# A change to a kernel

A Trainium2 kernel in raw Bass. Each change is traced through the code before it is run; then its result is given, and at the end why.

## The inputs

From the reference program:

~~~python
D_MODEL = 2048
BATCH = 1
SEQ = 512
DEPTH = 1
DEC_BATCH = 8
DEC_SEQ = 8
PAST_LEN = 2048
PAGE_SIZE = 128
D_CONV = D_MODEL // 2
CONV_GROUPS = 8
CONV_W = 31
HEAD_DIM = 128
N_HEADS = (D_MODEL // 2) // HEAD_DIM
N_KV_HEADS = 2
D_ATTN = N_HEADS * HEAD_DIM
D_MIX = D_CONV + D_ATTN
KV_W = N_KV_HEADS * HEAD_DIM
N_IDX_HEADS = 16
IDX_DIM = 64
TOPK_MAX = 256
Q_BLOCK = 128
ROPE_THETA = 10000.0
D_FF = 5632
FFN_CONV_W = 3
EPS = 1e-6
IN_SIZES = [D_CONV, D_CONV, D_ATTN, KV_W, KV_W, N_IDX_HEADS * IDX_DIM, IDX_DIM, N_IDX_HEADS]
IN_SPLITS = [sum(IN_SIZES[:i + 1]) for i in range(len(IN_SIZES) - 1)]
N_IN = sum(IN_SIZES)
kernel_name = 'hymba_conformer_dsa_convffn_step'
_drawn_inputs = setup_inputs
def setup_inputs(seed: int = 0) -> dict:
    key = jax.random.key(seed)
    ks = jax.random.split(key, 32)
    f32 = jnp.float32
    nrm = lambda k, shp, s: jax.random.normal(k, shp, f32) * s
    n_pages = PAST_LEN // PAGE_SIZE
    n_used = DEC_BATCH * n_pages
    n_pool = n_used + max(1, n_used // 4)
    page_table = jax.random.permutation(ks[0], n_pool)[:n_used].reshape(DEC_BATCH, n_pages).astype(jnp.int32)
    D = D_MODEL
    return {
        'x_prompt': nrm(ks[1], (BATCH, SEQ, D), 1.0),
        'x_sample': nrm(ks[2], (DEC_BATCH, DEC_SEQ, D), 1.0),
        'cache_k': nrm(ks[3], (DEPTH, n_pool, PAGE_SIZE, N_KV_HEADS, HEAD_DIM), 1.0),
        'cache_v': nrm(ks[4], (DEPTH, n_pool, PAGE_SIZE, N_KV_HEADS, HEAD_DIM), 1.0),
        'cache_kidx': nrm(ks[5], (DEPTH, n_pool, PAGE_SIZE, IDX_DIM), 1.0),
        'state_conv': nrm(ks[6], (DEPTH, DEC_BATCH, CONV_W - 1, D_CONV), 0.5),
        'state_ffn': nrm(ks[7], (DEPTH, DEC_BATCH, FFN_CONV_W - 1, 2 * D_FF), 1.0),
        'page_table': page_table,
        'c_prompt': nrm(ks[8], (BATCH, D), 1.0),
        'c_sample': nrm(ks[9], (DEC_BATCH, D), 1.0),
        'norm1': 1.0 + nrm(ks[10], (DEPTH, D), 0.02),
        'w_ada': nrm(ks[11], (DEPTH, D, 6 * D), 0.5 * D ** -0.5),
        'b_ada': nrm(ks[12], (DEPTH, 6 * D), 0.02),
        'w_in': nrm(ks[13], (DEPTH, D, N_IN), D ** -0.5),
        'g_q': 1.0 + nrm(ks[14], (DEPTH, HEAD_DIM), 0.02),
        'g_k': 1.0 + nrm(ks[15], (DEPTH, HEAD_DIM), 0.02),
        'w_dw_a': nrm(ks[16], (DEPTH, CONV_W, D_CONV), CONV_W ** -0.5),
        'b_dw_a': nrm(ks[17], (DEPTH, D_CONV), 0.02),
        'gn_g': 1.0 + nrm(ks[18], (DEPTH, D_CONV), 0.02),
        'gn_b': nrm(ks[19], (DEPTH, D_CONV), 0.02),
        'g_o': 1.0 + nrm(ks[20], (DEPTH, HEAD_DIM), 0.02),
        'w_out': nrm(ks[21], (DEPTH, D_MIX, D), D_MIX ** -0.5),
        'norm2': 1.0 + nrm(ks[22], (DEPTH, D), 0.02),
        'w_up': nrm(ks[23], (DEPTH, D, 2 * D_FF), D ** -0.5),
        'w_dw_f': nrm(ks[24], (DEPTH, FFN_CONV_W, 2 * D_FF), FFN_CONV_W ** -0.5),
        'b_dw_f': nrm(ks[25], (DEPTH, 2 * D_FF), 0.02),
        'w_down': nrm(ks[26], (DEPTH, D_FF, D), D_FF ** -0.5),
    }
def setup_inputs(seed=0):
    import zlib
    import numpy as np
    out = dict(_drawn_inputs(seed))
    spreads = {}
    factors = {'g_q': 8.0,
     'g_k': 2.809,
     'b_dw_a': 8.0,
     'gn_g': 38.73,
     'gn_b': 37.044,
     'g_o': 27.162,
     'norm2': 7.809,
     'b_dw_f': 8.0}
    for name, (base, spread) in spreads.items():
        noise = np.random.default_rng([zlib.crc32(name.encode()), seed]).standard_normal(out[name].shape)
        drawn = base * np.exp(spread * noise) if base else spread * noise
        out[name] = __import__('jax').numpy.asarray(drawn.astype(out[name].dtype))
    for name, factor in factors.items():
        out[name] = (out[name] * factor).astype(out[name].dtype)
    return out
~~~

## The kernel

This version passes the check below. Parts that the changes do not touch are left out, as marked.

~~~python
import numpy as np
import concourse.bass as bass
from concourse import mybir
from contextlib import ExitStack
F32 = mybir.dt.float32
F32R = mybir.dt.float32r
BF16 = mybir.dt.bfloat16
I32 = mybir.dt.int32
ACT = mybir.ActivationFunctionType
ALU = mybir.AluOpType
AX = mybir.AxisListType
D, SEQ, DB, DS = 2048, 512, 8, 8
NS = DB * DS
T = SEQ + NS
TH = T // 2
KT = D // 128
PAGES, PG = 16, 128
PAST = PAGES * PG
POOL = 160
HD, NH, NKV = 128, 8, 2
NIH, IDXD = 16, 64
DFF = 5632
FT = DFF // 128
CW = 31
NC = 9
# ... lines 26 to 28 left out
NEW = PAST + DS
PADK = PAST + NS
K_PROMPT, K_DEC = 128, 256
# ... lines 32 to 38 stand in the diff
U_QKV = U_MIX + 8 * 12
U_ADB = U_QKV + 12 * 2
U_OUT = U_ADB + 8 * 8
U_FFN = U_OUT + 16 * 2
ADA1, ADA2, ADA3 = 64, 64, 64
def const_table():
    cols, parts, at = {}, [], 0
# ... lines 46 to 52 left out
    def rot(d, n):
        r = np.zeros((n, n), np.float32)
        for m in range(n):
            lo = m % d < d // 2
# ... lines 57 to 70 left out
    scale = IDXD ** -0.5 * NIH ** -0.5
# ... lines 72 to 97 left out
class Tally:
    def __init__(self, base, i=0, per=0):
        self.base, self.i, self.per = base, i, per
        self.whole = ADA1 if base < U_QKV else ADA1 + ADA2 if base < U_ADB else ADA1 + ADA2 + ADA3
        self.whole_per = 8 if U_MIX <= base < U_QKV else 0
    def slot(self, k, n):
        assert self.per % n == 0
        return (self.base + k) % n
    def turn(self, k, n):
        return (self.base + k) // n + self.i * (self.per // n)
    def index(self, k):
        return self.base - self.whole + k + self.i * (self.per - self.whole_per)
class Chain:
    def __init__(self, eng, sem):
        self.eng, self.sem, self.n, self.sym, self.held = eng, sem, 0, 0, 0
# ... lines 113 to 118 left out
    def hold(self, ins):
        self.raise_(ins)
        self.held = self.n
    def catch(self):
        self.eng.wait_ge(self.sem, self.held + self.sym)
    def enter(self, i, start, per):
        self.start_n, self.per = self.n, per
        self.sym = (i - start) * per
    def leave(self, turns):
        assert self.n - self.start_n == self.per, ("raises a turn", self.n - self.start_n, self.per)
        self.n = self.start_n + turns * self.per
        self.sym = 0
def layer_program(nc, x_prompt, x_sample, cache_k, cache_v, cache_kidx, state_conv, state_ffn, page_table,
# ... lines 132 to 134 left out
    V, A, G = nc.vector, nc.scalar, nc.gpsimd
    mm, tr = nc.tensor.matmul, nc.tensor.transpose
    ctx = ExitStack()
    with ctx:
        def sb(name, shape, dt=F32):
            return ctx.enter_context(nc.sbuf_tensor(name, shape, dt))
        def at(offset, name, shape, dt=F32):
            with ExitStack() as inner:
                if offset:
                    inner.enter_context(nc.sbuf_tensor(f"below_{name}", [128, offset // 4], F32))
                return inner.enter_context(nc.sbuf_tensor(name, shape, dt))
        def sem(name):
            return ctx.enter_context(nc.semaphore(name))
        ident_t = sb("ident", [128, 128])
        ident = ident_t[:, :]
# ... lines 150 to 154 left out
        vT = sb("vT", [128, 8, 128])
# ... lines 156 to 163 left out
        tmp = sb("tmp", [128, 2, T])
        sq = sb("sq", [128, 2, T])
# ... lines 166 to 172 stand in the diff
        b8 = sb("b8", [NS, 8])
        small = sb("small", [128, 8, 8])
        ptab = sb("ptab", [1, DB * PAGES], I32)
        Osb = tmp[:, :, :].rearrange("p a b -> p (a b)")[:, 0:1024]
        TB = T * 4
        XB = KT * TB
        XH = at(0, "XH", [128, KT, T], F32R)
        XL = at(XB, "XL", [128, KT, T], F32R)
        o_c = 2 * XB
        n_small = cols["small"][1]
        cst = at(o_c, "cst", [128, n_small])
        o_tab = o_c + -(-n_small * 4 // 32) * 32
# ... lines 185 to 188 left out
        o_w = -(-(o_sc + 6144 + NEW * 4) // 32) * 32
# ... lines 190 to 193 left out
        xT = at(o_w, "xT", [128, KT, T])
# ... lines 195 to 222 left out
        PTd = at(o_tab + PADK * 4, "PTd", [128, PAGES + 1, NS])
        Pm = at(65536, "Pm", [128, 2, 512])
# ... lines 225 to 239 stand in the diff
        def pair(n, rows=128):
            return ps_all[0:rows, n:n + 2, 0:TH]
# ... lines 242 to 245 left out
        def cc(name, rows=128):
# ... lines 247 to 250 left out
        B_DWA, GN_G, GN_B, G_Q, G_K, G_O = 32, 40, 48, 56, 57, 58
# ... lines 252 to 257 left out
        s_hi, s_lo, s_used, s_au = sem("s_hi"), sem("s_lo"), sem("s_used"), sem("s_au")
# ... lines 259 to 263 left out
        s_sq, s_ssq, s_sqr = sem("s_sq"), sem("s_ssq"), sem("s_sqr")
# ... lines 265 to 287 left out
        s_dq, s_dy = sem("s_dq"), sem("s_dy")
        s_dos, s_dosq = sem("s_dos"), sem("s_dosq")
        s_x2 = [sem(f"s_xb{n}") for n in range(2)]
        s_x2t, s_x2e = sem("s_x2t"), sem("s_x2e")
# ... lines 292 to 302 stand in the diff
        def rows(ap, tiles):
            return ap.rearrange("(k p) n -> p k n", k=tiles)
# ... lines 305 to 322 left out
        def _(sp):
            def taken(n):
                sp.wait_ge(s_lo, n + 1)
            def multiplied(n):
                sp.wait_ge(s_au, n + 1)
            def weight(u, k, src, width):
                sp.dma_start(raw[:, u.slot(k, 4), :].rearrange("p (k n) -> p k n", n=width), src)\
                    .then_inc(s_raw[u.slot(k, 4)], 16)
            def chunk(u, k, mat, col, width=128, before=None):
                for h in range(2):
                    if before:
                        before(h)
                    else:
                        taken(u.index(k + h) - 4)
                    s = u.slot(k + h, 4)
                    sp.dma_start(raw[:, s, 0:8 * width].rearrange("p (k n) -> p k n", n=width),
                                 rows(mat[h * 1024:h * 1024 + 1024, bass.ds(col, width)], 8)).then_inc(s_raw[s], 16)
# ... lines 340 to 416 left out
            sp.wait_ge(s_doe, DB)
            for n in range(5):
                w(sp, s_x2t, 4 * (n - 1))
                src = x_prompt[0, n * 128:n * 128 + 128, :] if n < 4 else x_sample.rearrange("b t d -> (b t) d")
                sp.dma_start(xN2[0:128 if n < 4 else NS, n % 2, :], src).then_inc(s_x2[n % 2], 16)
            for c in range(2):
                chunk(Tally(U_OUT), 2 * c, wout, 128 * c, before=lambda h: multiplied(ADA1 + ADA2 + ADA3 - 4 + 2 * c + h))
# ... lines 424 to 486 stand in the diff
            G.memset(csT[:, :, NC:], 0.0).then_inc(s_ready, 1)
            def lo(u, k, n, width=1024):
                for m in range(k, k + n):
                    pool.wait_ge(s_hi, u.index(m) + 1)
                    G.tensor_tensor(wlo[:, u.slot(m, 2), 0:width], raw[:, u.slot(m, 4), 0:width],
                                    whi[:, u.slot(m, 2), 0:width].bitcast(F32), ALU.subtract).then_inc(s_lo, 1)
# ... lines 493 to 499 left out
            with pool.Fori(0, 8) as i:
                lo(Tally(U_MIX, i, 12), 0, 4)
                pool.wait_ge(s_ae, i + 1)
                pool.dma_start(nconv_s[0, :, 22:30, bass.ds(i * 128, 128)], cvs[:, 0, :]).then_inc(s_ao, 16)
                pool.dma_start(nconv_p[0, 0, :, bass.ds(i * 128, 128)], cvs[0:30, 1, :]).then_inc(s_ao, 16)
            with pool.Fori(0, 6) as i:
                lo(Tally(U_QKV, i, 4), 0, 4)
            pool.wait_ge(s_used, Tally(U_OUT).index(0) + 2)
            for b in range(DB):
                w(pool, s_dv, b - 1)
# ... lines 510 to 519 stand in the diff
            a = cols["ident"][0]
            act.dma_start(ident, consts[:, a:a + 128]).then_inc(s_cst, 16)
# ... lines 522 to 535 left out
            for n in range(5):
                src = x_prompt[0, n * 128:n * 128 + 128, :] if n < 4 else x_sample.rearrange("b t d -> (b t) d")
# ... lines 538 to 545 left out
            def hi(u, k, n=1, width=1024):
                for m in range(k, k + n):
                    act.wait_ge(s_raw[u.slot(m, 4)], (u.turn(m, 4) + 1) * 16)
                    act.wait_ge(s_used, u.index(m) + 1)
                    A.activation(whi[:, u.slot(m, 2), 0:width], raw[:, u.slot(m, 4), 0:width], ACT.Copy)\
                        .then_inc(s_hi, 1)
# ... lines 552 to 655 left out
            for u in range(34):
# ... lines 657 to 664 left out
                S = (u // 8 + 1) * 128
# ... lines 666 to 681 left out
            act.wait_ge(s_doe, DB)
            for k in range(KT):
                src = convT[:, k, :] if k < 8 else qT[:, k - 8, :]
                A.activation(XH[:, k, :], src, ACT.Copy).then_inc(s_mh, 1)
            hi(Tally(U_OUT), 0, 4)
# ... lines 687 to 755 stand in the diff
            def unit(u, m, dst, k0, first, last, width=128, kts=8, nn=0, stride=None, opH=None, opL=None, inc=True,
                     operand_from=None):
                stride = stride or width
                s = u.slot(m, 2)
                for k in range(kts):
                    if operand_from is not None:
                        pe.wait_ge(s_X, operand_from + k0 + k + 1)
# ... lines 763 to 774 left out
            def gemm(u, k, slot, rows_=128, operand_from=None):
                for m in range(2):
                    pe.wait_ge(s_lo, u.index(k + m) + 1)
                    unit(u, k + m, pair(2 * slot, rows_), m * 8, m == 0, m == 1, width=rows_, opH=XHt, opL=XLt,
                         operand_from=operand_from)
# ... lines 780 to 1076 left out
            def d_logits(b):
                pe.wait_ge(s_kte, 8 * b + 8)
                for ch in range(5):
                    S = 512 if ch < 4 else NS
# ... lines 1081 to 1140 left out
            def sum_x1(k, slot):
                pe.wait_ge(s_sq, k + (KT + 1))
                for t in range(2):
                    ins = mm(bank(6 + t, 128, 0, TH), ones[:, :], sq[:, slot, t * TH:t * TH + TH],
                             start=isinstance(k, int) and k == 0, stop=isinstance(k, int) and k == KT - 1)
                ins.then_inc(s_ssq, 1)
# ... lines 1147 to 1219 stand in the diff
            dve.wait_ge(s_cst, 48)
            V.tensor_copy(identB[:, :], ident)
# ... lines 1222 to 1226 left out
            for n, r in enumerate([59, 96, 88, 128, 120, 88, 88, 88]):
                if n % 4 == 0:
                    dve.wait_ge(s_vTt, n // 4 + 1)
                last = V.tensor_copy(vT[:, n, 0:r], bank(7 if n < 4 else 6, 128, n % 4 * 128, n % 4 * 128 + r))
                if n % 4 == 3:
                    last.then_inc(s_vTe, 1)
# ... lines 1233 to 1243 stand in the diff
            def modulation(norm, sc):
                link(STT(modA[:, :, :], adaT[:, sc:sc + KT, :], 1.0, norm().unsqueeze(2).to_broadcast([128, KT, NC]),
                         ALU.add, ALU.mult))
            def operand(n0, sh, scaled):
                at0 = n0 * 2 * KT
                for k in range(KT + 1):
                    if scaled and k % 4 == 0 and k < KT:
# ... lines 1251 to 1257 stand in the diff
                        TS(t[:, 0:SEQ], src[:, 0:SEQ], modA[:, k, 0:1], adaT[:, sh + k, 0:1], ALU.mult, ALU.add)
                        link(TT(by8(t[:, SEQ:T]), by8(src[:, SEQ:T]), modA[:, k, 1:].unsqueeze(2).to_broadcast([128, DB, DS]),
# ... lines 1260 to 1269 left out
            for k in range(KT):
                last = TT(xT[:, k, :], xT[:, k, :], rstd[:, :], ALU.mult)
# ... lines 1272 to 1321 left out
            for n in range(48):
                j, h = n // 16, n % 16
                S = (j + 2) * 128
# ... lines 1325 to 1487 left out
            for s in range(32 + 4):
# ... lines 1489 to 1492 left out
                if 0 <= s - 1 < 32:
                    u = s - 1
                    S = (u // 8 + 1) * 128
# ... lines 1496 to 1550 left out
            for k in range(KT):
                src = convT[:, k, :] if k < 8 else qT[:, k - 8, :]
                dve.wait_ge(s_mh, k + 1)
# ... lines 1554 to 1566 stand in the diff
                link.catch()
                TT(row[:, SEQ:T], row[:, SEQ:T], yS[:, :], ALU.add).then_inc(s_out, 1)
                dve.wait_ge(s_out, done)
            with dve.Fori(0, 8) as i:
                link.enter(i, 0, 2)
                for c in range(2):
                    dve.wait_ge(s_used, Tally(U_OUT, i, 4).index(2 * c + 1) + 3)
                    residual(2 * i + c, c, 32, 2 * i + (c + 1), s_x1)
                link.leave(8)
            dve.wait_ge(s_x1, 16)
            modulation(n2, 64)
# ... lines 1578 to 1658 stand in the diff
_OUTS = [(1, SEQ, D), (DB, DS, D), (1, 1, SEQ, NKV, HD), (1, 1, SEQ, NKV, HD), (1, 1, SEQ, IDXD), (1, 1, CW - 1, D // 2),
         (1, 1, 2, 2 * DFF), (1, DB, DS, NKV, HD), (1, DB, DS, NKV, HD), (1, DB, DS, IDXD), (1, DB, CW - 1, D // 2),
# ... lines 1661 to 1676 left out
~~~

## The check

Each version is built for the chip and then run in the instruction-level simulator with its race detector on. The run must end, and the outputs must be finite and agree with the reference within bounds. A version can fail by a data race, a semaphore race, a deadlock, NaN or inf, wrong values, a read of memory that it has not written, or a refusal by the build. The simulator fills memory that was never written with NaN and refuses most reads of bytes that still belong to an earlier tile. The race detector takes semaphore waits and drains, with what follows from them, as order. Queue order serves between TensorE's matmuls and transposes, except in the row-tile case below; on another engine it does not order a compute instruction's write after an earlier compute instruction's read, whatever the distance. It also counts as data races, when nothing orders them, two engines on one PSUM bank and 32-partition quadrant, reads included; two matmuls from different row tiles of one tiling mode into one bank and quadrant; and two Pool instructions in which different Q7 cores both read or both write the same 16 partitions, the cores being counted from each operand's start partition. A wait on an engine's compute instruction covers its earlier compute instructions. Most reads of SBUF or PSUM bytes last written under another tensor's name are refused, padding included.

## Change 1, to the kernel above

~~~diff
--- before.py
+++ after.py
@@ -32,7 +32,8 @@
 OUTSIDE, TAKEN, TAKEN_LIM, BLOCKED = -1e38, -3e38, -2e38, -1e30
 SCORE_BANKS = (4, 6, 7)
 KID = 8
-NG, GT = 22, 2
+NG, GT = 11, 4
+SN_T = 11
 U_ADA = 0
 U_IDX = U_ADA + 8 * 8
 U_MIX = U_IDX + 9 * 2
@@ -166,7 +167,6 @@
         stage = sb("stage", [128, 512])
         rotG = sb("rotG", [128, 2, 128])
         yS = sb("yS", [128, NS])
-        uS = sb("uS", [128, 2, 2 * DB])
         kS = sb("kS", [NS, 128])
         dum = sb("dum", [128, 1])
         mx8 = sb("mx8", [128, 4, 8])
@@ -225,15 +225,21 @@
         PTs = at(65536 + 4096, "PTs", [128, 2, 512])
         qD = at(o_tab + PADK * 4 + 8192, "qD", [128, DB, NH, DS])
         xN2 = at(o_tab, "xN2", [128, 2, D])
-        gH = at(o_c, "gH", [128, 2, GT, T], F32R)
-        gL = at(o_c + 2 * GT * TB, "gL", [128, 2, GT, T], F32R)
-        o_f = o_w + KT * TB
+        o_x = o_w + 576
+        x1T = at(o_x, "x1T", [128, KT, T])
+        gH = at(o_c, "gH", [128, GT + 1, T], F32R)
+        gL = at(o_c + (GT + 1) * TB, "gL", [128, GT + 1, T], F32R)
+        o_f = o_x + KT * TB
         up = at(o_f, "up", [128, 2, 2 + SEQ])
         us = at(o_f + 4128, "us", [128, 2, DB, 2 + DS])
-        o_g = o_c + 4 * GT * TB
-        sN = at(o_g, "sN", [16, 2, GT * 128])
-        sF = at(o_g + 2048, "sF", [128, 2 * GT, 16])
-        fo = at(o_f + 4800, "fo", [16, 2, 2, GT * 128])
+        sF = at(o_f + 4800, "sF", [128, FT * 2, 2 * DB])
+        uS = at(o_f + 10432, "uS", [128, 2, 2 * GT, 2 * DB])
+        uP = at(o_f + 11456, "uP", [128, 2, 2 * GT, 2])
+        foS = at(o_f + 11584, "foS", [128, 2, 128])
+        foP = at(o_f + 12608, "foP", [4 * GT, 2, 128])
+        sN = at(o_tab, "sN", [128, SN_T * 128])
+        yst = [tmp[:, 0, 0:512], tmp[:, 1, 0:512], sq[:, 0, 0:512], sq[:, 1, 0:512]]
+        yss = stage[0:NS, :].rearrange("p (a c) -> p a c", c=128)
         ps_all = ctx.enter_context(nc.psum_tensor("ps", [128, 8, 512], F32))
         def bank(n, rows=128, c0=0, c1=512):
             return ps_all[0:rows, n, c0:c1]
@@ -292,11 +298,17 @@
         s_mh = sem("s_mh")
         s_x1 = sem("s_x1")
         s_sn, s_snt, s_sne = sem("s_sn"), sem("s_snt"), sem("s_sne")
-        s_g1, s_gl, s_gt, s_g, s_gh = sem("s_g1"), sem("s_gl"), sem("s_gt"), sem("s_g"), sem("s_gh")
-        s_uv, s_fot, s_foe, s_foo = sem("s_uv"), sem("s_fot"), sem("s_foe"), sem("s_foo")
-        s_yt, s_ye, s_yo = sem("s_yt"), sem("s_ye"), [sem("s_yo0"), sem("s_yo1")]
+        s_gl, s_gt, s_g, s_gh = sem("s_gl"), sem("s_gt"), sem("s_g"), sem("s_gh")
+        s_uv, s_t0, s_c3 = sem("s_uv"), sem("s_t0"), sem("s_c3")
+        s_up0 = sem("s_up0")
+        s_fot, s_foe, s_foo = sem("s_fot"), sem("s_foe"), [sem("s_foo0"), sem("s_foo1")]
+        s_yt, s_ye, s_yo = sem("s_yt"), sem("s_ye"), [sem(f"s_yo{n}") for n in range(4)]
         s_end = sem("s_end")
         block = ctx.enter_context(nc.Block())
+        def slot_of(par, j):
+            return j if j else GT * par
+        def by8(ap):
+            return ap.rearrange("p (b t) -> p b t", t=DS)
         def w(eng, s, v):
             if not isinstance(v, int) or v > 0:
                 eng.wait_ge(s, v)
@@ -424,63 +436,59 @@
             with sp.Fori(1, 8) as i:
                 for c in range(2):
                     chunk(Tally(U_OUT, i, 4), 2 * c, wout, i * 256 + 128 * c)
-            def up_units(u, k, g, q):
-                j, v = q // 2, q % 2
-                chunk(u, k, wup, g * (GT * 128) + (v * DFF + j * 128))
-            def state_load(g):
-                w(sp, s_snt, g)
+            def up_units(u, k, g, j, rows_of=None):
                 for v in range(2):
-                    sp.dma_start(sN[:, v, :], state_ffn[0].rearrange("b r c -> (b r) c")
-                                 [:, bass.ds(g * (GT * 128) + v * DFF, GT * 128)]).then_inc(s_sn, 16)
+                    def before(h):
+                        taken(u.index(k + 2 * v + h) - 4)
+                        if rows_of is not None and h + v == 0:
+                            rows_ready(rows_of)
+                    chunk(u, k + 2 * v, wup, g * (GT * 128) + (v * DFF + j * 128), before=before)
+            def down_unit(u, k, g, m):
+                taken(u.index(k) - 4)
+                weight(u, k, rows(wdn[bass.ds(g * (GT * 128), GT * 128), m * 256:m * 256 + 256], GT), 256)
             def rows_ready(g):
-                sp.wait_ge(s_foe, 2 * g + 2)
-            def down_unit(u, k, g, m, rows_of=None):
-                taken(u.index(k) - 4)
-                if rows_of is not None:
-                    rows_ready(rows_of)
-                weight(u, k, rows(wdn[bass.ds(g * (GT * 128), GT * 128), m * 512:m * 512 + 512], GT), 512)
-            def ffn_out(g):
+                sp.wait_ge(s_foe, g + 1)
+            def ffn_out(g, par):
                 for v in range(2):
                     cs = bass.ds(g * (GT * 128) + v * DFF, GT * 128)
-                    sp.dma_start(nffn_p[0, 0, :, cs], fo[0:2, 0, v, :]).then_inc(s_foo, 16)
-                    sp.dma_start(nffn_s[0].rearrange("b r c -> (b r) c")[:, cs], fo[:, 1, v, :]).then_inc(s_foo, 16)
-            for q in range(2):
-                up_units(Tally(U_FFN), 2 * q, 0, q)
-            sp.wait_ge(s_x1, KT)
-            state_load(0)
-            for q in range(2, 4):
-                up_units(Tally(U_FFN), 2 * q, 0, q)
-            def group(u, g):
-                state_load(g)
-                for q in range(4):
-                    up_units(u, 3 * q, g, q)
-                    down_unit(u, 3 * q + 2, g - 1, q, rows_of=g - 1 if q == 1 else None)
-                    if q == 1:
-                        ffn_out(g - 1)
-            with sp.Fori(0, 10) as r:
-                group(Tally(U_FFN + 8, r, 24), 2 * r + 1)
-                group(Tally(U_FFN + 20, r, 24), 2 * r + 2)
-            group(Tally(U_FFN + 8 + 240), 21)
-            for m in range(4):
-                down_unit(Tally(U_FFN + 8 + 252), m, 21, m)
-            rows_ready(21)
-            ffn_out(21)
-            for n in range(20):
-                tt, q = n // 4, n % 4
+                    sp.dma_start(nffn_s[0].rearrange("b r c -> (b r) c")[:, cs].rearrange("r (j c) -> j r c", c=128),
+                                 foS[64 * v:64 * v + 64, par, :]).then_inc(s_foo[par], 16)
+                    sp.dma_start(nffn_p[0, 0, :, cs].rearrange("r (j c) -> j r c", c=128),
+                                 foP[8 * v:8 * v + 8, par, :]).then_inc(s_foo[par], 16)
+            for h in range(8):
+                sp.dma_start(sN[16 * h:16 * h + 16, :], state_ffn[0].rearrange("b r c -> (b r) c")
+                             [:, h * SN_T * 128:(h + 1) * SN_T * 128]).then_inc(s_sn, 16)
+            for j in range(GT):
+                up_units(Tally(U_FFN), 4 * j, 0, j)
+            def group(u, g, par):
+                up_units(u, 0, g + 1, 0)
+                for m in range(8):
+                    down_unit(u, 4 + m, g, m)
+                up_units(u, 12, g + 1, 1)
+                up_units(u, 16, g + 1, 2, rows_of=g)
+                ffn_out(g, par)
+                up_units(u, 20, g + 1, 3)
+            with sp.Fori(0, 5) as r:
+                group(Tally(U_FFN + 16, r, 48), 2 * r, 0)
+                group(Tally(U_FFN + 40, r, 48), 2 * r + 1, 1)
+            for m in range(8):
+                down_unit(Tally(U_FFN + 256), m, 10, m)
+            rows_ready(10)
+            ffn_out(10, 0)
+            for n in range(KT):
                 sp.wait_ge(s_ye, n + 1)
-                if tt < 4:
-                    sp.dma_start(y_p[0, tt * 128:tt * 128 + 128, q * 512:q * 512 + 512], tmp[:, n % 2, 0:512])\
-                        .then_inc(s_yo[n % 2], 16)
-                else:
-                    sp.dma_start(y_s.rearrange("b t d -> (b t) d")[:, q * 512:q * 512 + 512], tmp[0:NS, n % 2, 0:512])\
-                        .then_inc(s_yo[n % 2], 16)
+                cs = slice(n * 128, n * 128 + 128)
+                sp.dma_start(y_p[0, :, cs].rearrange("(t p) c -> p t c", p=128),
+                             yst[n % 4].rearrange("p (t c) -> p t c", c=128)).then_inc(s_yo[n % 4], 16)
+                sp.dma_start(y_s.rearrange("b t d -> (b t) d")[:, cs], yss[:, n % 4, :]).then_inc(s_yo[n % 4], 16)
             sp.wait_ge(s_end, 16)
             sp.wait_ge(s_kio, 32)
             sp.wait_ge(s_ao, 8 * 32)
             sp.wait_ge(s_vo, 4 * 32)
-            sp.wait_ge(s_foo, NG * 64)
-            for n in range(2):
-                sp.wait_ge(s_yo[n], 160)
+            sp.wait_ge(s_foo[0], 6 * 64)
+            sp.wait_ge(s_foo[1], 5 * 64)
+            for n in range(4):
+                sp.wait_ge(s_yo[n], 4 * 32)
         @block.gpsimd
         def _(pool):
             G.memset(ones[:, :], 1.0).then_inc(s_ready, 1)
@@ -510,10 +518,10 @@
                 pages_of(pool, lambda k: Vp[:, b % 2, k, :], cache_v, b, 0, PAGES, s_vp[b % 2])
             with pool.Fori(0, 8) as i:
                 lo(Tally(U_OUT, i, 4), 0, 4)
-            lo(Tally(U_FFN), 0, 8)
-            with pool.Fori(0, 21) as i:
-                lo(Tally(U_FFN + 8, i, 12), 0, 12)
-            lo(Tally(U_FFN + 8 + 252), 0, 4)
+            with pool.Fori(0, 2) as i:
+                lo(Tally(U_FFN, i, 8), 0, 8)
+            with pool.Fori(0, 31) as i:
+                lo(Tally(U_FFN + 16, i, 8), 0, 8)
         @block.scalar
         def _(act):
             act.dma_start(cst[:, :], consts[:, 0:n_small]).then_inc(s_cst, 16)
@@ -687,69 +695,122 @@
             def square_x1(k, slot):
                 act.wait_ge(s_x1, k + 1)
                 act.wait_ge(s_ssq, k + (KT - 1))
-                A.activation(sq[:, slot, :], xT[:, bass.ds(k, 1), :].rearrange("p a t -> p (a t)"), ACT.Square).then_inc(s_sq, 1)
+                A.activation(sq[:, slot, :], x1T[:, bass.ds(k, 1), :].rearrange("p a t -> p (a t)"), ACT.Square).then_inc(s_sq, 1)
             with act.Fori(1, 8) as i:
                 for c in range(2):
                     hi(Tally(U_OUT, i, 4), 2 * c, 2)
                     square_x1(2 * i + (c - 2), c)
+            for half in range(2):
+                act.wait_ge(s_snt, half + 1)
+                if half == 0:
+                    A.activation(sF[:, :, :].rearrange("p (h i) r -> p i h r", i=SN_T)[:, 0:8],
+                                 ps_all[:, 4:6, :].rearrange("p a (i h r) -> p (a i) h r", h=8, r=16), ACT.Copy).then_inc(s_sne, 1)
+                else:
+                    A.activation(sF[:, :, :].rearrange("p (h i) r -> p i h r", i=SN_T)[:, 8:11],
+                                 bank(4, 128, 0, 384).rearrange("p (i h r) -> p i h r", h=8, r=16), ACT.Copy).then_inc(s_sne, 1)
             square_x1(KT - 2, 0)
             square_x1(KT - 1, 1)
             act.wait_ge(s_ssq, 2 * KT)
             A.activation(halves(rstd[:, :]), pair(6), ACT.Sqrt, bias=eps[:, 0:1], scale=1.0 / D).then_inc(s_sqr, 1)
             hi(Tally(U_FFN), 0, 2)
             operand_hi(1)
-            def fo_rows(g, j):
-                act.wait_ge(s_fot, 2 * g + j + 1)
-                if j == 0:
-                    w(act, s_foo, 64 * g)
-                for v in range(2):
-                    A.activation(fo[0:2, 0, v, j * 128:j * 128 + 128], bank(5, 2, v * 256, v * 256 + 128), ACT.Copy)
-                    last = A.activation(fo[0:16, 1, v, j * 128:j * 128 + 128], bank(5, 16, v * 256 + 128, v * 256 + 256),
-                                        ACT.Copy)
-                last.then_inc(s_foe, 1)
+            def up_evac(u, k, g, j, v):
+                e = 8 * g + 2 * j + v
+                ch = g * GT + (j + v * FT)
+                act.wait_ge(s_used, u.index(k) + 3)
+                w(act, s_c3, e - 1)
+                s_ = by8(bank(2 * v + 1, 128, SEQ - TH, TH))
+                A.activation(up[:, v, 2:2 + TH], bank(2 * v, 128, 0, TH), ACT.Copy)
+                A.activation(up[:, v, 2 + TH:], bank(2 * v + 1, 128, 0, SEQ - TH), ACT.Copy)
+                A.activation(us[:, v, :, 2:], s_, ACT.Copy)
+                A.activation(us[:, v, :, 0:2], sF[:, bass.ds(ch, 1), :].rearrange("p a (b r) -> p (a b) r", r=2), ACT.Copy)\
+                    .then_inc(s_uv, 1)
+                act.wait_ge(s_uv, e + 1)
+                if v == 1:
+                    w(act, s_gt, 4 * g + j)
+                bias, tap = vT[:, 2, bass.ds(ch, 1)], vT[:, 5, bass.ds(ch, 1)]
+                A.activation(tmp[:, v, 0:SEQ], up[:, v, 0:SEQ], ACT.Identity, bias=bias, scale=tap)
+                A.activation(by8(tmp[:, v, SEQ:T]), us[:, v, :, 0:DS], ACT.Identity, bias=bias, scale=tap).then_inc(s_t0, 1)
             def silu_gate(g, j):
-                act.wait_ge(s_g1, 2 * g + j + 1)
+                e = 8 * g + 2 * j
+                act.wait_ge(s_c3, e + 1)
+                w(act, s_gh, 4 * g + j)
                 A.activation(sq[:, 0, :], tmp[:, 0, :], ACT.Silu).then_inc(s_gl, 1)
-            def g_hi(g, j, par):
-                act.wait_ge(s_gt, 2 * g + j + 1)
-                A.activation(gH[:, par, j, :], sq[:, 1, :], ACT.Copy).then_inc(s_gh, 1)
-            def group_end(g, par):
-                fo_rows(g, 1)
-                g_hi(g, 1, par)
-            def group(u, g, par, down=True):
-                n = 3 if down else 2
-                if down:
-                    hi(u, 0, 2)
-                    group_end(g - 1, 1 - par)
-                    hi(u, 2, 1)
-                hi(u, n, 2)
-                silu_gate(g, 0)
-                if down:
-                    hi(u, 5, 1)
-                hi(u, 2 * n, 2)
-                fo_rows(g, 0)
-                g_hi(g, 0, par)
-                if down:
-                    hi(u, 8, 1)
-                hi(u, 3 * n, 2)
-                silu_gate(g, 1)
-                if down:
-                    hi(u, 11, 1)
-            group(Tally(U_FFN), 0, 0, down=False)
-            with act.Fori(0, 10) as r:
-                group(Tally(U_FFN + 8, r, 24), 2 * r + 1, 1)
-                group(Tally(U_FFN + 20, r, 24), 2 * r + 2, 0)
-            group(Tally(U_FFN + 8 + 240), 21, 1)
-            hi(Tally(U_FFN + 8 + 252), 0, 2)
-            group_end(21, 1)
-            hi(Tally(U_FFN + 8 + 252), 2, 2)
-            for n in range(20):
-                if n % 2:
-                    act.wait_ge(s_yt, n + 1)
-                    w(act, s_yo[1], 16 * (n // 2))
-                    act.wait_ge(s_ye, n)
-                    r_ = 128 if n < 16 else NS
-                    A.activation(tmp[0:r_, 1, 0:512], bank(4 + n % 4, r_), ACT.Copy).then_inc(s_ye, 1)
+            def g_hi(g, j, slot):
+                act.wait_ge(s_gt, 4 * g + j + 1)
+                A.activation(gH[:, slot, :], sq[:, 1, :], ACT.Copy).then_inc(s_gh, 1)
+            def fo_rows(g, par):
+                act.wait_ge(s_fot, g + 1)
+                w(act, s_foo[par], (g - par) * 32)
+                A.activation(foS[:, par, :], bank(5, 128, 0, 128), ACT.Copy)
+                A.activation(foP[:, par, :], bank(5, 16, 128, 256), ACT.Copy).then_inc(s_foe, 1)
+            def up_pair(u, k, g, j, first=False):
+                hi(u, k + 1)
+                hi(u, k + 2)
+                hi(u, k + 3)
+                up_evac(u, k + 1, g, j, 0)
+                hi(u, k + 4)
+                silu_gate(g, j)
+            act.wait_ge(s_up0, 1)
+            u = Tally(U_FFN)
+            for j in range(GT):
+                if j:
+                    hi(u, 4 * j + 1)
+                    up_evac(u, 4 * j - 1, 0, j - 1, 1)
+                    hi(u, 4 * j + 2)
+                    g_hi(0, j - 1, slot_of(0, j - 1))
+                else:
+                    hi(u, 2)
+                hi(u, 4 * j + 3)
+                up_evac(u, 4 * j + 1, 0, j, 0)
+                hi(u, 4 * j + 4)
+                silu_gate(0, j)
+            def group(u, g, par):
+                before = Tally(u.base - 24, u.i, u.per) if u.base > U_FFN + 16 else None
+                for j in range(GT):
+                    k = 8 + 4 * j if j else 0
+                    at_ = k - 1 if j != 1 else 3
+                    hi(u, k + 1)
+                    if j != 1:
+                        up_evac(u, k - 1, g if j == 0 else g + 1, GT - 1 if j == 0 else j - 1, 1)
+                    hi(u, k + 2)
+                    if j != 1:
+                        g_hi(g if j == 0 else g + 1, GT - 1 if j == 0 else j - 1, slot_of(par if j == 0 else 1 - par, GT - 1 if j == 0 else j - 1))
+                    hi(u, k + 3)
+                    up_evac(u, k + 1, g + 1, j, 0)
+                    hi(u, k + 4)
+                    silu_gate(g + 1, j)
+                    if j == 0:
+                        hi(u, 5)
+                        up_evac(u, 3, g + 1, 0, 1)
+                        hi(u, 6)
+                        g_hi(g + 1, 0, slot_of(1 - par, 0))
+                        for m in range(7, 10):
+                            hi(u, m)
+                        fo_rows(g, par)
+                        for m in range(10, 13):
+                            hi(u, m)
+            with act.Fori(0, 5) as r:
+                group(Tally(U_FFN + 16, r, 48), 2 * r, 0)
+                group(Tally(U_FFN + 40, r, 48), 2 * r + 1, 1)
+            u = Tally(U_FFN + 256)
+            hi(u, 1)
+            up_evac(u, -1, 10, 3, 1)
+            g_hi(10, 3, 3)
+            def y_rows(n):
+                act.wait_ge(s_yt, n + 1)
+                w(act, s_yo[n % 4], 32 * (n // 4))
+                A.activation(yst[n % 4], bank(n % 2), ACT.Copy)
+                A.activation(yss[:, n % 4, :], bank(4, NS, n % 4 * 128, n % 4 * 128 + 128), ACT.Copy).then_inc(s_ye, 1)
+            for m in range(2, 8):
+                hi(u, m)
+                if m == 4:
+                    fo_rows(10, 0)
+                if m >= 4:
+                    y_rows(2 * m - 8)
+                    y_rows(2 * m - 7)
+            for n in range(8, KT):
+                y_rows(n)
         @block.tensor
         def _(pe):
             pe.sem_inc(s_used, 2)
@@ -1147,73 +1208,77 @@
             out_turn(1)
             with pe.Fori(2, 8) as i:
                 out_turn(i)
+            pe.wait_ge(s_sn, 128)
+            for i in range(SN_T):
+                if i == 8:
+                    pe.wait_ge(s_sne, 1)
+                ins = tr(bank(4 + i % 8 // 4, 128, i % 4 * 128, i % 4 * 128 + 128), sN[:, i * 128:i * 128 + 128], ident)
+                if i in (7, SN_T - 1):
+                    ins.then_inc(s_snt, 1)
             sum_x1(KT - 2, 0)
             sum_x1(KT - 1, 1)
-            def state_rows(g, j):
-                pe.wait_ge(s_uv, 4 * g + 2 * j + 2)
-                w(pe, s_foe, 2 * g + j)
-                for v in range(2):
-                    tr(bank(5, 2, v * 256, v * 256 + 128), up[:, v, SEQ:], ident)
-                    ins = tr(bank(5, 16, v * 256 + 128, v * 256 + 256), uS[:, v, :], ident)
-                ins.then_inc(s_fot, 1)
-            def down(u, k, g, par, m, tail=False):
-                gh = lambda kk, t: gH[:, par, kk, t * TH:t * TH + TH]
-                gl = lambda kk, t: gL[:, par, kk, t * TH:t * TH + TH]
+            def state_rows(g, par):
+                pe.wait_ge(s_c3, 8 * g + 8)
+                w(pe, s_foe, g)
+                tr(bank(5, 128, 0, 128), uS[:, par, :, :].rearrange("p q r -> p (q r)"), ident)
+                tr(bank(5, 4 * GT, 128, 256), uP[:, par, :, :].rearrange("p q r -> p (q r)"), ident).then_inc(s_fot, 1)
+            def up_gemm(u, k, g, j, v, operand_from=None):
+                e = 8 * g + 2 * j + v
+                w(pe, s_uv, e - 1)
+                gemm(u, k, v, operand_from=operand_from)
+            def down(u, k, g, par, m):
+                gh = lambda kk, t: gH[:, slot_of(par, kk), t * TH:t * TH + TH]
+                gl = lambda kk, t: gL[:, slot_of(par, kk), t * TH:t * TH + TH]
                 pe.wait_ge(s_lo, u.index(k) + 1)
-                for nn in range(4):
-                    n = 4 * m + nn
-                    if nn == 0 and not tail:
-                        pe.wait_ge(s_uv, 4 * (g + 1) + m)
-                    else:
-                        pe.wait_ge(s_dy, 16 * g + (n + 1))
-                    ins = unit(u, k, pair(6 if nn % 2 else 2 * (1 - m % 2)), 0, True, True, width=128, kts=GT, nn=nn,
-                               stride=512, opH=gh, opL=gl, inc=(nn == 3))
-                    if nn < 3:
+                for nn in range(2):
+                    n = 2 * m + nn
+                    pe.wait_ge(s_dy, 16 * g + n + 1)
+                    if n == 1 and not isinstance(g, int):
+                        pe.wait_ge(s_uv, 8 * g + 10)
+                    ins = unit(u, k, pair(2 if nn else 6), 0, True, True, width=128, kts=GT, nn=nn,
+                               stride=256, opH=gh, opL=gl, inc=(nn == 1))
+                    if nn == 0:
                         ins.then_inc(s_dq, 1)
-            def group(u, g, par, with_down=True):
-                pe.wait_ge(s_sn, 32 * (g + 1))
-                w(pe, s_sne, g)
-                for j in range(GT):
-                    for v in range(2):
-                        ins = mm(bank(4, 128, (2 * j + v) * 16, (2 * j + v) * 16 + 16), sN[:, v, j * 128:j * 128 + 128],
-                                 ident[0:16, 0:16], start=True, stop=True)
-                ins.then_inc(s_snt, 1)
-                for q in range(4):
-                    if with_down:
-                        pe.wait_ge(s_dy, 16 * g + (4 * q - 15))
-                        if q == 0:
-                            pe.wait_ge(s_uv, 4 * g - 1)
-                        gemm(u, 3 * q, q % 2)
-                        if q == 0:
-                            pe.wait_ge(s_g, 2 * g)
-                        down(u, 3 * q + 2, g - 1, 1 - par, q)
-                    else:
-                        w(pe, s_uv, q - 1)
-                        gemm(u, 2 * q, q % 2, operand_from=2 * KT if q == 0 else None)
-                    if q % 2:
-                        state_rows(g, q // 2)
-            group(Tally(U_FFN), 0, 0, False)
-            with pe.Fori(0, 10) as r:
-                group(Tally(U_FFN + 8, r, 24), 2 * r + 1, 1)
-                group(Tally(U_FFN + 20, r, 24), 2 * r + 2, 0)
-            group(Tally(U_FFN + 248), 21, 1)
+            def group(u, g, par):
+                up_gemm(u, 0, g + 1, 0, 0)
+                up_gemm(u, 2, g + 1, 0, 1)
+                pe.wait_ge(s_g, 4 * g + 4)
+                for m in range(8):
+                    down(u, 4 + m, g, par, m)
+                    if m == 3:
+                        state_rows(g, par)
+                for j in range(1, GT):
+                    if j == 1:
+                        pe.wait_ge(s_dy, 16 * g + 18)
+                    up_gemm(u, 8 + 4 * j, g + 1, j, 0)
+                    up_gemm(u, 10 + 4 * j, g + 1, j, 1)
+            for j in range(GT):
+                up_gemm(Tally(U_FFN), 4 * j, 0, j, 0, operand_from=2 * KT if j == 0 else None)
+                up_gemm(Tally(U_FFN), 4 * j + 2, 0, j, 1)
+            with pe.Fori(0, 5) as r:
+                group(Tally(U_FFN + 16, r, 48), 2 * r, 0)
+                group(Tally(U_FFN + 40, r, 48), 2 * r + 1, 1)
+            def y_tr(n):
+                pe.wait_ge(s_dy, 16 * 10 + n + 3)
+                w(pe, s_ye, n - 1)
+                for t in range(4):
+                    tr(bank(n % 2, 128, t * 128, t * 128 + 128), x1T[:, n, t * 128:t * 128 + 128], ident)
+                tr(bank(4, NS, n % 4 * 128, n % 4 * 128 + 128), x1T[:, n, SEQ:T], ident).then_inc(s_yt, 1)
+            pe.wait_ge(s_uv, 88)
             pe.wait_ge(s_g, 44)
-            for m in range(4):
-                down(Tally(U_FFN + 260), m, 21, 1, m, True)
-            pe.wait_ge(s_dy, NG * KT + 2)
-            pe.wait_ge(s_foe, 2 * NG)
-            for n in range(20):
-                tt, q = n // 4, n % 4
-                r = 128 if tt < 4 else NS
-                w(pe, s_ye, n - 3)
-                for j in range(4):
-                    ins = tr(bank(4 + n % 4, r, j * 128, j * 128 + 128), xT[:, 4 * q + j, tt * 128:tt * 128 + r], ident)
-                ins.then_inc(s_yt, 1)
+            for m in range(8):
+                down(Tally(U_FFN + 256), m, 10, 0, m)
+                if m == 1:
+                    state_rows(10, 0)
+                if m >= 1:
+                    y_tr(2 * m - 2)
+                    y_tr(2 * m - 1)
+            y_tr(14)
+            y_tr(15)
         @block.vector
         def _(dve):
             link = Chain(dve, s_dve)
             TT, TS, STT = V.tensor_tensor, V.tensor_scalar, V.scalar_tensor_tensor
-            by8 = lambda ap: ap.rearrange("p (b t) -> p b t", t=DS)
             dve.sem_inc(s_dy, 2)
             V.memset(eps[:, 0:1], EPS).then_inc(s_ready, 1)
             V.memset(eps[:, 1:2], HD * EPS).then_inc(s_ready, 1)
@@ -1233,11 +1298,11 @@
             dve.wait_ge(s_vTe, 2)
             TS(rotG[:, 0, :], cc("rot128"), v0(G_Q), None, ALU.mult)
             TS(rotG[:, 1, :], cc("rot128"), v0(G_K), None, ALU.mult)
-            def x_in(n, bk, s_in, s_out):
+            def x_in(n, bk, s_in, s_out, to=xT):
                 tt, q = n // 4, n % 4
                 r = 128 if tt < 4 else NS
                 dve.wait_ge(s_in, n + 1)
-                V.tensor_copy(xT[:, 4 * q:4 * q + 4, tt * 128:tt * 128 + r],
+                V.tensor_copy(to[:, 4 * q:4 * q + 4, tt * 128:tt * 128 + r],
                               bank(bk).rearrange("p (j t) -> p j t", j=4)[:, :, 0:r]).then_inc(s_out, 1)
             for n in range(20):
                 x_in(n, n % 4, s_xt, s_xe)
@@ -1251,7 +1316,7 @@
                         dve.wait_ge(s_ade, 5 + k // 4)
                     if k < KT:
                         t = tmp[:, k % 2, :]
-                        src = xT[:, k, :]
+                        src = xT[:, k, :] if scaled else x1T[:, k, :]
                         if not scaled:
                             link(TT(t, src, rstd[:, :], ALU.mult))
                             src = t
@@ -1554,13 +1619,13 @@
                 TT(XL[:, k, :], src, XH[:, k, :].bitcast(F32), ALU.subtract).then_inc(s_X, 1)
             dve.wait_ge(s_X, 2 * KT)
             for n in range(20):
-                x_in(n, 4 + n % 4, s_x2t, s_x2e)
+                x_in(n, 4 + n % 4, s_x2t, s_x2e, x1T)
             dve.wait_ge(s_x2e, 20)
             def residual(n, slot, gate, done, s_out):
                 a, b_ = bank(2 * slot, 128, 0, TH), bank(2 * slot + 1, 128, 0, SEQ - TH)
                 gp = adaT[:, bass.ds(n + gate, 1), 0:1].rearrange("p a c -> p (a c)")
                 gs = adaT[:, bass.ds(n + gate, 1), 1:NC].rearrange("p a c -> p (a c)").unsqueeze(2).to_broadcast([128, DB, DS])
-                row = xT[:, bass.ds(n, 1), :].rearrange("p a t -> p (a t)")
+                row = x1T[:, bass.ds(n, 1), :].rearrange("p a t -> p (a t)")
                 link.hold(TT(by8(yS[:, :]), by8(bank(2 * slot + 1, 128, SEQ - TH, TH)), gs, ALU.mult))
                 STT(row[:, 0:TH], a, gp, row[:, 0:TH], ALU.mult, ALU.add)
                 STT(row[:, TH:SEQ], b_, gp, row[:, TH:SEQ], ALU.mult, ALU.add)
@@ -1578,81 +1643,72 @@
             dve.wait_ge(s_sqr, 12)
             link(V.reciprocal(rstd[:, :], rstd[:, :]))
             operand(1, 48, False)
-            V.memset(up[:, :, 0:2], 0.0)
+            V.memset(up[:, :, 0:2], 0.0).then_inc(s_up0, 1)
             dve.wait_ge(s_x2e, 20)
-            def conv3(g, j, v):
+            def conv3(g, j, v, par):
+                e = 8 * g + 2 * j + v
                 ch = g * GT + (j + v * FT)
-                bias = vT[:, 2, bass.ds(ch, 1)]
                 tap = lambda k: vT[:, 5 + k, bass.ds(ch, 1)]
                 pa, sa = tmp[:, v, 0:SEQ], by8(tmp[:, v, SEQ:T])
-                link.hold(TS(pa, up[:, v, 0:SEQ], tap(0), bias, ALU.mult, ALU.add))
-                link(TS(sa, us[:, v, :, 0:DS], tap(0), bias, ALU.mult, ALU.add))
+                dve.wait_ge(s_t0, e + 1)
+                if j == 0 and v == 0:
+                    w(dve, s_fot, g - 1)
                 link.hold(STT(pa, up[:, v, 1:1 + SEQ], tap(1), pa, ALU.mult, ALU.add))
                 link(STT(sa, us[:, v, :, 1:1 + DS], tap(1), sa, ALU.mult, ALU.add))
-                link.hold(STT(pa, up[:, v, 2:2 + SEQ], tap(2), pa, ALU.mult, ALU.add))
-                last = STT(sa, us[:, v, :, 2:2 + DS], tap(2), sa, ALU.mult, ALU.add)
-                if v == 0:
-                    last.then_inc(s_g1, 1)
+                V.tensor_copy(uS[:, par, v * GT + j, :].rearrange("p (b r) -> p b r", r=2), us[:, v, :, DS:])
+                V.tensor_copy(uP[:, par, v * GT + j, :], up[:, v, SEQ:])
+                STT(pa, up[:, v, 2:2 + SEQ], tap(2), pa, ALU.mult, ALU.add)
+                STT(sa, us[:, v, :, 2:2 + DS], tap(2), sa, ALU.mult, ALU.add).then_inc(s_c3, 1)
+                if v == 1:
+                    dve.wait_ge(s_c3, e + 1)
+            def gate(g, j):
+                dve.wait_ge(s_gl, 4 * g + j + 1)
+                TT(sq[:, 1, :], sq[:, 0, :], tmp[:, 1, :], ALU.mult).then_inc(s_gt, 1)
+            def gate_lo(g, j, slot):
+                dve.wait_ge(s_gh, 4 * g + j + 1)
+                TT(gL[:, slot, :], sq[:, 1, :], gH[:, slot, :].bitcast(F32), ALU.subtract).then_inc(s_g, 1)
+            def pair_turn(g, j, par):
+                conv3(g, j, 0, par)
+                conv3(g, j, 1, par)
+                gate(g, j)
+                gate_lo(g, j, slot_of(par, j))
+            def down_out(u, k, g, n):
+                if n % 2 == 0:
+                    dve.wait_ge(s_dq, 8 * g + (n // 2 + 1))
                 else:
-                    link(last)
-            def up_out(done, g, j, v):
-                q = 2 * j + v
-                dve.wait_ge(s_used, done + 3)
-                w(dve, s_fot, 2 * g + j)
-                V.tensor_copy(up[:, v, 2:2 + TH], bank(2 * v, 128, 0, TH))
-                V.tensor_copy(up[:, v, 2 + TH:], bank(2 * v + 1, 128, 0, SEQ - TH))
-                V.tensor_copy(us[:, v, :, 0:2], sF[:, q, :].rearrange("p (b r) -> p b r", r=2))
-                s_ = by8(bank(2 * v + 1, 128, SEQ - TH, TH))
-                V.tensor_copy(uS[:, v, :].rearrange("p (b r) -> p b r", r=2), s_[:, :, DS - 2:])
-                V.tensor_copy(us[:, v, :, 2:], s_).then_inc(s_uv, 1)
-                dve.wait_ge(s_uv, 4 * g + q + 1)
-            def gate(g, j, par):
-                dve.wait_ge(s_gl, 2 * g + j + 1)
-                TT(sq[:, 1, :], sq[:, 0, :], tmp[:, 1, :], ALU.mult).then_inc(s_gt, 1)
-                dve.wait_ge(s_gh, 2 * g + j + 1)
-                TT(gL[:, par, j, :], sq[:, 1, :], gH[:, par, j, :].bitcast(F32), ALU.subtract).then_inc(s_g, 1)
-            def group_end(g, par):
-                conv3(g, 1, 1)
-                gate(g, 1, par)
-            def group(u, g, par, with_down=True):
-                if with_down:
-                    group_end(g - 1, 1 - par)
-                dve.wait_ge(s_snt, g + 1)
-                V.tensor_copy(sF[:, :, :], bank(4, 128, 0, 2 * GT * 16).rearrange("p (q r) -> p q r", r=16)).then_inc(s_sne, 1)
-                dve.wait_ge(s_sne, g + 1)
-                for q in range(4):
-                    j, v = q // 2, q % 2
-                    up_out(u.index((3 if with_down else 2) * q + 1), g, j, v)
-                    if with_down:
-                        down_out(u, 3 * q + 2, g - 1, q)
-                    if q < 3:
-                        conv3(g, j, v)
-                    if q == 1:
-                        gate(g, 0, par)
-            def down_out(u, k, g, m):
-                for nn in range(4):
-                    n = 4 * m + nn
-                    if nn < 3:
-                        dve.wait_ge(s_dq, 12 * g + (3 * m + nn + 1))
-                    else:
-                        dve.wait_ge(s_used, u.index(k) + 3)
-                    residual(n, 3 if nn % 2 else 1 - m % 2, 80, 16 * g + (n + 3), s_dy)
-            group(Tally(U_FFN), 0, 0, False)
-            with dve.Fori(0, 10) as r:
-                link.enter(r, 0, 76)
-                group(Tally(U_FFN + 8, r, 24), 2 * r + 1, 1)
-                group(Tally(U_FFN + 20, r, 24), 2 * r + 2, 0)
-                link.leave(10)
-            group(Tally(U_FFN + 248), 21, 1)
-            group_end(21, 1)
-            for m in range(4):
-                down_out(Tally(U_FFN + 260), m, 21, m)
-            for n in range(0, 20, 2):
-                dve.wait_ge(s_yt, n + 1)
-                w(dve, s_yo[0], 16 * (n // 2))
-                w(dve, s_ye, n)
-                r_ = 128 if n < 16 else NS
-                V.tensor_copy(tmp[0:r_, 0, 0:512], bank(4 + n % 4, r_)).then_inc(s_ye, 1)
+                    dve.wait_ge(s_used, u.index(k + n // 2) + 3)
+                residual(n, 1 if n % 2 else 3, 80, 16 * g + (n + 3), s_dy)
+            for j in range(GT):
+                if j < GT - 1:
+                    pair_turn(0, j, 0)
+                else:
+                    conv3(0, j, 0, 0)
+            def group(u, g, par):
+                conv3(g, GT - 1, 1, par)
+                gate(g, GT - 1)
+                gate_lo(g, GT - 1, GT - 1)
+                conv3(g + 1, 0, 0, 1 - par)
+                down_out(u, 4, g, 0)
+                conv3(g + 1, 0, 1, 1 - par)
+                down_out(u, 4, g, 1)
+                gate(g + 1, 0)
+                down_out(u, 4, g, 2)
+                gate_lo(g + 1, 0, slot_of(1 - par, 0))
+                for n in range(3, 16):
+                    down_out(u, 4, g, n)
+                pair_turn(g + 1, 1, 1 - par)
+                pair_turn(g + 1, 2, 1 - par)
+                conv3(g + 1, 3, 0, 1 - par)
+            with dve.Fori(0, 5) as r:
+                link.enter(r, 0, 64)
+                group(Tally(U_FFN + 16, r, 48), 2 * r, 0)
+                group(Tally(U_FFN + 40, r, 48), 2 * r + 1, 1)
+                link.leave(5)
+            conv3(10, 3, 1, 0)
+            gate(10, 3)
+            gate_lo(10, 3, 3)
+            for n in range(16):
+                down_out(Tally(U_FFN + 256), 0, 10, n)
 _INS = ['x_prompt', 'x_sample', 'cache_k', 'cache_v', 'cache_kidx', 'state_conv', 'state_ffn', 'page_table',
         'c_prompt', 'c_sample', 'norm1', 'w_ada', 'b_ada', 'w_in', 'g_q', 'g_k', 'w_dw_a', 'b_dw_a', 'gn_g', 'gn_b',
         'g_o', 'w_out', 'norm2', 'w_up', 'w_dw_f', 'b_dw_f', 'w_down']
~~~

### Trace

1. The hunks in order.
- Constants: NG=11, GT=4, SN_T=11.
- `uS` leaves the fixed tensors.
- Layout: x1T at o_w+576, five-slot gH/gL, new sF, uS, uP, foS, foP, sN, and `yst`/`yss` views on tmp, sq, stage.
- Semaphores: s_t0, s_c3, s_up0 added, s_foo[2], s_yo[4], s_g1 dropped.
- SP: eight sN loads, 16 + 10*24 + 8 weight units, per-tile y stores.
- Pool: `lo` counts.
- ACT: sF copies, `up_evac`, silu, g_hi, fo_rows, y_rows.
- PE: sN transposes, up/down groups, state_rows, y_tr.
- DVE: x_in into x1T, conv3, gates, residuals.

2. Layout. TB=2304. sF is 88*16*4=5632, and 4800+5632=10432, where uS starts. uS 1024 gives 11456, uP 128 gives 11584, foS 1024 gives 12608, foP ends at 13632. All are multiples of 32. gL ends at o_c+23040. The lines that fix `o_sc` and `n_small` are left out, so neither the gap to x1T nor the total can be formed here.

3. State load. Channel tile is h*11+i. The transpose puts (h,r) in columns i*128+16h+r, and `"p (h i) r -> p i h r"` restores it. Tiles 0-7 fill banks 4 and 5; i==8 waits `s_sne` 1 before bank 4 is reused; ACT waits `s_snt` 1 then 2. The loads count 8*16=128, as PE waits. Does sN overwrite xN2 while it is read? SP has passed the late U_OUT `taken` waits, which need PE units finished; PE's own early out-turn lines are left out.

4. Units. Pool takes 2*8+31*8=264, and SP sends 16+240+8=264. ACT casts 0..16 in the opening, 1..24 in each group, 1..7 in the tail. A down unit is 4*256=1024 wide, equal to the default width. The counts meet.

5. up/down PSUM. up_gemm e uses pair(2v) and waits `s_uv` e-1, so evacuation e-2 is done. At g=0, down n=0 writes banks 6,7; n=1 writes banks 2,3 after `pe.wait_ge(s_uv, 8 * g + 10)`, that is evacuation 9, the last reader of pair 2. Down n waits s_dy 16g+n+1, which is residual n-2 complete. At j==1 the wait is 16g+18, all sixteen residuals. In the tail `s_uv` 88 covers evacuation 87. Closed.

6. SBUF reuse on ACT. Does up_evac overwrite tmp[:,0] under its own earlier Silu read? Queue order does not serve, but the preceding g_hi waits s_gt, whose gate waited s_gl from that Silu. For tmp[:,1], `w(act, s_gt, 4 * g + j)` covers the previous gate. `up` and `us` are held by `s_c3` e-1, which itself follows s_t0. The zero columns of `up` are covered by s_up0.

7. sq and gH. gate rewrites sq[:,1] after gate_lo read it on DVE; between them `dve.wait_ge(s_c3, e + 1)` waits on a later DVE instruction, covering the read. Silu's write of sq[:,0] waits s_c3 from a conv after the previous gate. Slots 1-3 of gH are single: g_hi(g+1,1) comes after hi(17), which needs unit 15 done, beyond down units 4-11. Slot 0/4 alternates by parity.

8. Chain count. conv3 raises 2, with 16 convs per turn: 32. Residuals raise 32. The sum 64 matches `link.enter(r, 0, 64)`. The old 76 was 4*5+4*6+32, consistent with the same counting.

9. State outputs. Row q*16+b*2+r with q=4v+j gives foS[64v:64v+64]; foP uses 2 rows per q. s_foo adds 64 per group: 6*64 and 5*64 at the end. fo_rows waits (g-par)*32, so 64 at g=2 and g=3. uS parity reuse waits `s_fot` g-1. SP's rows_ready before unit 16 is met by fo_rows after hi(9), so no cycle.

10. Tail, banks 0 and 1. `y_tr(n)` transposes into bank n%2 and waits `w(pe, s_ye, n - 1)`: y_rows up to n-2 are finished. For n=2, bank 0 was last read by y_rows(0). Two-deep rotation is right for these banks.

11. Tail, bank 4. The same `y_tr(n)` also issues `tr(bank(4, NS, n % 4 * 128, ...))`, and `y_rows(n)` reads `bank(4, NS, n % 4 * 128, ...)`. Columns rotate by four, yet the bank is always 4 and the 64 partitions are always quadrants 0 and 1. Is y_rows(n-1)'s read ordered before y_tr(n)'s write?

12. n=1 first. y_rows(0) follows hi(4), which waits for unit 2. PE issues y_tr(0) and y_tr(1) before unit 2, so y_tr(1) precedes y_rows(0). That pair is ordered.

13. n=2. PE runs unit 2, then y_tr(2), waiting s_dy 165 and s_ye 1. The value s_ye=1 is y_rows(0) only. y_rows(1) waits `s_yt` 2, already met by y_tr(1), then copies bank 1 and bank 4 columns 128:256. Meanwhile y_tr(2) writes bank 0 and then bank 4 columns 256:384. s_dy comes from DVE residual 2, which waits PE and never y_rows(1). ACT has no wait on s_yt 3 until y_rows(2). Nothing orders the pair in either direction. At the end, y_tr(15) waits s_ye 14, leaving y_rows(14)'s bank-4 read open too.

14. The Trainium skill's PSUM page says TensorE writing and ScalarE reading one bank and quadrant collide even at disjoint columns. The removed code used banks 4+n%4 with s_ye n-3, which kept each live read in its own bank.

15. Could the tail hang before this? y_tr(4) needs s_ye 3 from y_rows(2), after hi(5), which needs unit 3, and PE has finished that. y_tr(6) needs y_rows(4) after hi(6), needing unit 4, also finished. y_tr(8) needs y_rows(6) after hi(7), needing unit 5, finished. No cycle.

16. Weighing. The group pipeline closes on its counts, and no value error appears. The unformed space total leaves a smaller risk of a build refusal. The missing order between y_rows(1)'s bank-4 read and y_tr(2)'s bank-4 write follows from printed lines and holds for later tiles as well. The forecast is a data race of the PSUM bank kind in the output tail.

Verdict before the run: it fails with a data race (chance of passing: 6 in 100).

### Result

The version failed with a data race.

~~~text
PsumBankConflict: PSUM bank conflict (core 0): PE WRITE(ps) and the earlier Activation READ(ps) both use PSUM bank 4, partitions 0-31, and nothing orders them: the earlier instruction is Activation instruction #1479 and engine PE is only synchronized with Activation instructions through #1477.
Prior Instruction I-9057 : ACT Activation out=[dt.float32@stage_set+128:[[512, 64], [1, 128]]] in=[dt.float32@ps_set+2176:[[4096, 64], [1, 128]], 0, 1, 0] func=ActivationFunctionType.Copy  update:S[s_ye]++1
Current Instruction I-17921 :  PE Matmult out=[dt.float32@ps_set+2304:[[4096, 64], [1, 128]]] in=[dt.float32@ident_set:[[128, 128], [1, 128]], dt.float32@x1T_set+1664:[[9216, 128], [1, 64]]] start_tensor_calc=True stop_tensor_calc=True is_transpose=True tile_size=(128, 64) tile_position=(0, 0)  update:S[s_yt]++1
~~~

## Trying a fix

Step 13 of the trace found this: y_tr(2) is PE I-17921 and y_rows(1) is Activation #1479, with PE synchronized only through #1477. Repair: alternate banks 4 and 5. Waiting `s_ye` n instead would deadlock y_tr(1) before unit 2. Bank 5 needs fo_rows(10) finished first.

~~~diff
--- before.py
+++ after.py
@@ -802,8 +802,8 @@
                 w(act, s_yo[n % 4], 32 * (n // 4))
                 A.activation(yst[n % 4], bank(n % 2), ACT.Copy)
-                A.activation(yss[:, n % 4, :], bank(4, NS, n % 4 * 128, n % 4 * 128 + 128), ACT.Copy).then_inc(s_ye, 1)
+                A.activation(yss[:, n % 4, :], bank(4 + n % 2, NS, n % 4 * 128, n % 4 * 128 + 128), ACT.Copy).then_inc(s_ye, 1)
             for m in range(2, 8):
                 hi(u, m)
-                if m == 4:
+                if m == 3:
                     fo_rows(10, 0)
                 if m >= 4:
@@ -1264,5 +1264,7 @@
                 for t in range(4):
                     tr(bank(n % 2, 128, t * 128, t * 128 + 128), x1T[:, n, t * 128:t * 128 + 128], ident)
-                tr(bank(4, NS, n % 4 * 128, n % 4 * 128 + 128), x1T[:, n, SEQ:T], ident).then_inc(s_yt, 1)
+                if n == 1:
+                    pe.wait_ge(s_foe, 11)
+                tr(bank(4 + n % 2, NS, n % 4 * 128, n % 4 * 128 + 128), x1T[:, n, SEQ:T], ident).then_inc(s_yt, 1)
             pe.wait_ge(s_uv, 88)
             pe.wait_ge(s_g, 44)
~~~

Both outputs of a tile now rotate over two banks, so `s_ye` n-1 covers the last read of each. The new `s_foe` 11 wait protects bank 5. It does not hang: fo_rows(10) now follows hi(3), which needs only unit 1, and state_rows(10) precedes y_tr(1). No count or space total changes. The remaining risk is a later fault in the output tail that the first stop hid. Chance of passing: 87 in 100.

The patched version passed the check.

The run confirms that two-bank rotation orders the sample rows under the existing `s_ye` wait, and that the tail with `fo_rows(10, 0)` at m == 3 finishes; it was not run on a chip. The patch cures the fault. It gives up one freedom: `y_tr(1)` now waits for `fo_rows(10, 0)`. No run tested the new `s_foe` wait alone. Moving each `y_tr` pair one unit later and waiting `s_ye` n would also do, but gives up the two-deep overlap.

## Why change 1 failed

The rule comes from the stated check: two engines on one PSUM bank and 32-partition quadrant must be ordered, whatever columns they touch. Before the change, four banks under a wait trailing by four kept that order, and `pe.wait_ge(s_foe, 2 * NG)` protected bank 5.

A chip can be harmed too (not run): the Trainium skill's PSUM page reports that a TensorE write overlapping a ScalarE read in one bank and quadrant raises `PSUM_COLLISION`, even at disjoint columns, and colliding reads mostly return wrong data.

The trace in hindsight. The forecast was right, and steps 11 to 13 decided it; they hold. Recounted and confirmed: 264 units, the chain sum 64 and the old 76, `s_dy` 165 for n=2, `s_ye` 14 for `y_tr(15)`, and gL's end at o_c+23040. Step 2's space total and step 3's question on sN over xN2 rested on left-out lines. The patched version passes with both layouts unchanged, which settles them for the build and the simulator only. No second fault was named.

To carry over. When a PSUM output rotates through column ranges inside one bank, count the reuse wait by bank and quadrant: a wait that trails by two needs two banks, or two disjoint sets of quadrants, however many column slots there are. When the second bank has another user, check that its last read is ordered too.
